# A change to a kernel

A Trainium2 kernel in raw Bass. Each change is traced through the code before it is run; then its result is given, and at the end why.

## The inputs

From the reference program:

~~~python
D_MODEL = 1024
BATCH = 1
SEQ = 512
DEPTH = 1
CTX_LEN = 256
GRID_W = 64
EPS = 1e-6
MIX_WIDTH = D_MODEL
GLA_WIDTH = MIX_WIDTH // 2
DIFF_WIDTH = MIX_WIDTH - GLA_WIDTH
GLA_HEADS = 4
GLA_DV = GLA_WIDTH // GLA_HEADS
GLA_DK = GLA_DV // 2
GLA_QK = GLA_HEADS * GLA_DK
GLA_GATE_RANK = 16
GLA_GATE_NORM = 16.0
GLA_CHUNK = 64
DIFF_HEADS = 4
DIFF_DV = DIFF_WIDTH // DIFF_HEADS
DIFF_DH = DIFF_DV // 2
ROPE_BASE = 10000.0
ROPE_AXIS_DIM = DIFF_DH // 2
Q_BLOCK = 128
FFN_HIDDEN = ((8 * D_MODEL // 3 + 255) // 256) * 256
IN_SIZES = (GLA_QK, GLA_QK, GLA_WIDTH, GLA_WIDTH, 2 * GLA_GATE_RANK, DIFF_WIDTH, DIFF_WIDTH, DIFF_WIDTH)
W_IN_COLS = sum(IN_SIZES)
POOL_WINDOWS = (2, 4, 8, 16)
N_POOL_GROUPS = len(POOL_WINDOWS)
POOL_GROUP_DIM = D_MODEL // 8
POOL_W = N_POOL_GROUPS * POOL_GROUP_DIM
FOX_HEADS = 8
FOX_HEAD_DIM = 64
FOX_W = FOX_HEADS * FOX_HEAD_DIM
OFF_POOL = 0
OFF_Q = OFF_POOL + POOL_W
OFF_K = OFF_Q + FOX_W
OFF_V = OFF_K + FOX_W
OFF_F = OFF_V + FOX_W
def setup_inputs(seed=0):
    out = dict(first_inputs(seed))
    for name, value in second_inputs(seed + 1).items():
        if name != "x":
            out[name + "_2"] = value
    return out
def setup_inputs(seed=0):
    import zlib
    import numpy as np
    out = dict(_drawn_inputs(seed))
    spreads = {}
    factors = {'b_mod': 3.4,
     'norm1_g': 7.922,
     'gla_gate_bias': 7.413,
     'gla_norm_g': 8.0,
     'diff_q_norm_g': 8.0,
     'diff_k_norm_g': 8.0,
     'diff_lambda_q': 7.992,
     'diff_lambda_k': 7.442,
     'diff_norm_g': 64.0,
     'norm2_g': 7.656,
     'conv_b_2': 64.0,
     'mix_pre_g_2': 8.0,
     'mix_post_g_2': 8.0,
     'b_forget_2': 4.08,
     'pool_scale_2': 8.0,
     'w_fox_br_2': 2.722,
     'xa_pre_g_2': 8.0,
     'xa_post_g_2': 26.093,
     'mem_g_2': 8.0,
     'ffn_pre_g_2': 8.0,
     'ffn_post_g_2': 28.455}
    for name, (base, spread) in spreads.items():
        noise = np.random.default_rng([zlib.crc32(name.encode()), seed]).standard_normal(out[name].shape)
        drawn = base * np.exp(spread * noise) if base else spread * noise
        out[name] = __import__('jax').numpy.asarray(drawn.astype(out[name].dtype))
    for name, factor in factors.items():
        out[name] = (out[name] * factor).astype(out[name].dtype)
    return out
~~~

## The kernel

This version passes the check below. Parts that the changes do not touch are left out, as marked.

~~~python
import itertools
import math
from collections import namedtuple
from contextlib import ExitStack
import numpy as np
import concourse.bass as bass
from concourse import mybir
F32 = mybir.dt.float32
F32R = mybir.dt.float32r
U8 = mybir.dt.uint8
ALU = mybir.AluOpType
ACT = mybir.ActivationFunctionType
AX = mybir.AxisListType
D = 1024
S = 512
# ... lines 16 to 22 left out
VECS = [("norm1_g", 8), ("norm2_g", 8), ("mix_pre_g_2", 8), ("mix_post_g_2", 8), ("xa_pre_g_2", 8),
        ("xa_post_g_2", 8), ("mem_g_2", 8), ("ffn_pre_g_2", 8), ("ffn_post_g_2", 8), ("b_mod", 48),
# ... lines 25 to 27 left out
VCOL = {}
_at = 0
for _n, _c in VECS:
# ... lines 31 to 36 stand in the diff
        plan.append((key, w, c0, cn, k0, nk, raw))
    def mt(key, w, c0, nk, cn=128):
        for k0 in range(0, nk, 8):
            add(key + (k0,), w, c0, cn, k0, min(8, nk - k0))
    def tok(key, w, c0):
        for k0 in range(0, 8, 2):
            add(key + (k0,), w, c0, 512, k0, 2)
    tok(("gv",), "w_in", 512)
    mt(("gd",), "w_in", 1536, 8, 32)
    for i in range(2):
        mt(("gk", i), "w_in", 256 + 128 * i, 8)
    tok(("dv",), "w_in", 2592)
    for i in range(4):
        mt(("dk", i), "w_in", 2080 + 128 * i, 8)
    for i in range(2):
        mt(("gq", i), "w_in", 128 * i, 8)
    for i in range(4):
        mt(("gr", i), "w_in", 1024 + 128 * i, 8)
    for i in range(4):
        mt(("dq", i), "w_in", 1568 + 128 * i, 8)
    for m in range(8):
        mt(("wo", m), "w_out", 128 * m, 8)
# ... lines 59 to 72 left out
    for i in range(4):
        mt(("zu", i), "w_in_2", 128 * i, 8)
    for m in range(8):
        mt(("gp", m), "w_in_2", 2056 + 128 * m, 8)
        if m == 0:
            add(("pw",), "pool_w_2", 0, 128, 0, 4)
        mt(("pb", m), "w_pool_br_2", 128 * m, 4)
    for m in range(8):
        mt(("gf", m), "w_in_2", 3080 + 128 * m, 8)
    for m in range(8):
        mt(("fb", m), "w_fox_br_2", 128 * m, 4)
    for m in range(8):
        mt(("mo", m), "w_mix_out_2", 128 * m, 8)
    for m in range(4):
        mt(("mk", m), "w_xkv_2", 128 * m, 8)
    tok(("mv",), "w_xkv_2", 512)
    tok(("xq",), "w_xq_2", 0)
    for m in range(8):
        mt(("xo", m), "w_xo_2", 128 * m, 4)
    for half in range(2):
        if half == 0:
            tok(("f2w",), "w_up_2", (0, FF))
        for j in range(11 * half + (0 if half else 2), 11 * half + 11):
            mt(("f2g", j), "w_up_2", 128 * j, 8)
            mt(("f2u", j), "w_up_2", FF + 128 * j, 8)
# ... lines 98 to 103 stand in the diff
        self.e = e
        self.met = {}
    def wait_ge(self, sem, value):
        if value > self.met.get(id(sem), 0):
            self.met[id(sem)] = value
            self.e.wait_ge(sem, value)
Sems = namedtuple("Sems", [
    "cc", "vec", "cm", "x", "const", "out",
    "hi", "lo_v", "lo_g", "used",
    "act", "dve",
# ... lines 114 to 120 stand in the diff
    "hnq", "hnt", "hnc", "hns", "hng", "hnv", "hno",
    "lsub", "lexp", "lmul", "lp", "lat", "hop", "hosq", "hov", "mg", "rsilu",
    "kqh", "kql", "fqh", "fql", "cbp", "cbs", "sc", "mx", "ng", "ex", "drec", "dnl", "dw", "fst", "pwv", "pwg",
# ... lines 124 to 128 left out
class Order:
    def __init__(self, names):
        self.value = {n: i + 1 for i, n in enumerate(names)}
    def __getitem__(self, name):
        return self.value[name]
JOBS = (["ctx", "x"] + [f"dk{i}{p}" for i in range(4) for p in "xc"] + ["h0", "h1", "dq0", "dq1", "dq2", "dq3",
        "h2", "h3", "d0", "d1", "d2", "d3", "norm2", "mixpre", "mem", "mixpost", "xapre", "xapost", "ffnpre", "ffnpost"])
def build(nc, ap, out):
# ... lines 137 to 142 stand in the diff
            return ctx.enter_context(nc.semaphore(name))
        def place(name, shape, dt, at):
            with ExitStack() as own:
                own.enter_context(nc.sbuf_tensor(name + "_at", [128, at // 4], F32))
                return own.enter_context(nc.sbuf_tensor(name, [128] + list(shape), dt))
        KB = 1024
        o = 4
        def fix(name, shape, dt=F32):
            nonlocal o
            n = int(np.prod(shape)) * (1 if dt == U8 else 4)
# ... lines 153 to 155 left out
        vec = fix("vec", [NV])
        ident = fix("ident", [128])
        ones = fix("ones", [128])
# ... lines 159 to 166 left out
        modv = fix("modv", [48, 2])
        gsv = fix("gsv", [4, 8])
        small = fix("small", [64])
# ... lines 170 to 174 left out
        R = [fix(f"R{i}", [512]) for i in range(2)]
        tmp = [fix(f"tmp{i}", [512]) for i in range(4)]
        XT0 = o
        xT = fix("xT", [8, 512])
# ... lines 179 to 183 left out
        pall = ctx.enter_context(nc.psum_tensor("pall", [128, 4096], F32))
        def work(name, shape, dt, kb):
            assert kb * KB + int(np.prod(shape)) * 4 <= WN, (name, kb, WN / KB)
            return place(name, shape, dt, W0 + int(kb * KB))
        def over_x(name, shape, kb):
            return place(name, shape, F32, XT0 + kb * KB)
        def bank(b, n=512, c=0):
            return pall[:, 512 * b + c:512 * b + c + n]
        def v(name, i=0, n=1):
            c = VCOL[name][0] + i
            return vec[:, c:c + n]
        def f(a):
            return a.bitcast(F32)
        def win(a):
            return a.rearrange("p (w t) -> p w t", t=128)
# ... lines 199 to 213 stand in the diff
        hcl = work("hcl", [8, 256], F32R, 40)
        Kd = work("Kd", [4, 768], F32, 48)
        Vd = work("Vd", [6, 512], F32, 60)
# ... lines 217 to 227 left out
        S_ = work("S_", [2, 2, 4, 128], F32, 40)
# ... lines 229 to 233 left out
        AT = work("AT", [2, 512], F32, 122)
        Kh = [work(f"Kh{i}", [768], F32R, a) for i, a in enumerate((94, 72))]
        Kl = [work(f"Kl{i}", [768], F32R, a + 3) for i, a in enumerate((94, 72))]
        Qh = [work(f"Qh{i}", [512], F32R, a + 6) for i, a in enumerate((94, 72))]
        Ql = [work(f"Ql{i}", [512], F32R, a + 8) for i, a in enumerate((94, 72))]
# ... lines 239 to 241 left out
        PT = [work(f"PT{i}", [6, 128], F32, a) for i, a in enumerate((88, 91, 44))]
        acc = work("acc", [512], F32, 124)
# ... lines 244 to 265 left out
        cb = [work(f"cb{i}", [512], F32, 118 + 2 * i) for i in range(2)] + [R[1], tmp[3]]
# ... lines 267 to 288 left out
        MT = [work(f"MT{i}", [2, 128], F32, 20 + i) for i in range(3)]
# ... lines 290 to 295 left out
        s_m = [sem(f"s_m{i}") for i in range(14)]
# ... lines 297 to 300 left out
        offs = [0]
        for (_, _, _, cn, _, nk, _) in plan:
            offs.append(offs[-1] + 128 * cn * nk)
        on_pool = {1, 2} | set(range(J[("dk", 2, 0)], J[("wo", 0, 0)] + 1))
        lo_count = [sum((i in on_pool) == (j in on_pool) for i in range(j + 1)) for j in range(len(plan))]
        def lo_done(j):
            return (s.lo_g if j in on_pool else s.lo_v), lo_count[j]
        def cols(j):
            return plan[j][3] * plan[j][5]
        NORMS = ([("A", i) for i in range(16)] + [("n2", i) for i in range(8)] + [("mixpre", i) for i in range(8)]
                 + [("mem", i) for i in range(8)] + [("xapre", i) for i in range(8)] + [("ffnpre", i) for i in range(8)])
        nt_at = Order(NORMS)
        by_pool = {(n, i) for n in ("mixpre", "xapre", "ffnpre") for i in range(1, 8, 2)}
        ml_at = Order([n for n in NORMS if n not in by_pool])
# ... lines 315 to 326 stand in the diff
        fills = []
        for half in range(2):
            fills += [("f1w", i) for i in range(4)] if half == 0 else []
# ... lines 330 to 335 left out
        at = {n: i % 8 for i, n in enumerate(fills)}
# ... lines 337 to 340 left out
        for i, n in enumerate(p[:2] for p in parts if p[2] == 0):
# ... lines 342 to 346 left out
        at |= {n: i % 8 for i, n in enumerate(fills)}
# ... lines 348 to 354 left out
        at |= {n: i % 8 for i, n in enumerate(fills)}
# ... lines 356 to 372 left out
        block = ctx.enter_context(nc.Block())
        @block.sync
        def _(e):
            w = Waits(e)
            def load(j):
                if j >= 4:
# ... lines 379 to 400 stand in the diff
                e.dma_start(out[:, k, :], xT[:, k, :]).then_inc(s.out, 16)
            w.wait_ge(s.out, 128)
        @block.scalar
        def _(e):
# ... lines 405 to 407 left out
            made = [0]
            def use_exp():
                if table[0] != "exp":
# ... lines 411 to 417 stand in the diff
                    made[0] = j + 1
            def used(key):
                w.wait_ge(s.used, J[key] + 1)
            def root(name, m, n, dim):
                k = job[name]
                r = R[k % 2][:, 0:n]
                use_exp()
                w.wait_ge(s.p_sum, k)
                e.activation(r, m, ACT.Ln, bias=eps, scale=1.0 / dim).then_inc(s.act, 1)
# ... lines 427 to 430 left out
                e.activation(W[:, 0:n], r, ACT.Square, scale=math.sqrt(0.5 / dim)).then_inc(s.root, 1)
            def square_of(g, k, x):
                if k == 0:
                    e.activation(acc[:, :], x, ACT.Square).then_inc(s.sqa, 1)
                    return
                if k > 3 and k < 7:
                    w.wait_ge(s.sqadd, 6 * g + k - 3)
# ... lines 438 to 479 stand in the diff
                    e.dma_start(mraw[i % 4][:, :], ap["wmod"][16 + i]).then_inc(s_m[4 + i % 4], 16)
            def gate(i):
# ... lines 482 to 484 left out
                e.activation(G1[:, :], bank(2, 768), ACT.Identity, bias=v("gla_gate_bias", 2 * z + hp)).then_inc(s.g1, 1)
# ... lines 486 to 491 left out
                e.activation(G2[:, :], G2[:, :], ACT.Ln, bias=1.0).then_inc(s.gl, 1)
            w.wait_ge(s.mt, nt_at["A", 14])
# ... lines 494 to 504 left out
            e.activation(small[:, 4:6], bank(6, 2), ACT.Exp).then_inc(s.lam_a, 1)
# ... lines 506 to 520 left out
            w.wait_ge(s.g_const, 3)
# ... lines 522 to 536 left out
            def key_squares(i):
                b = 2 * (i % 2)
                used(("dk", i, 0))
                if i:
                    w.wait_ge(s.p_sum, job[f"dk{i - 1}x"])
                e.activation(tmp[0][:, :], bank(b), ACT.Square).then_inc(s.hnq, 1)
                if i:
                    w.wait_ge(s.p_sum, job[f"dk{i - 1}c"])
                e.activation(tmp[1][:, 0:256], bank(b + 1, 256), ACT.Square).then_inc(s.hnq, 1)
# ... lines 546 to 589 left out
            def out_square(h):
# ... lines 591 to 594 left out
                e.activation(tmp[1][:, :], bank(4 + h % 2), ACT.Square).then_inc(s.hosq, 1)
# ... lines 596 to 598 left out
            def query_square(i):
                used(("dq", i, 0))
                w.wait_ge(s.p_sum, job[f"dq{i - 1}" if i else "dk3x"])
                e.activation(tmp[0][:, :], bank(i % 3), ACT.Square).then_inc(s.hnq, 1)
# ... lines 603 to 622 left out
            e.activation(rS[:, :, :], rS[:, :, :], ACT.Silu).then_inc(s.rsilu, 1)
# ... lines 624 to 671 left out
            for n in range(20):
# ... lines 673 to 679 left out
                if n < 16:
                    for c in (1, 0):
# ... lines 682 to 685 left out
                        e.activation(EB[n % 3][c][:, :], bank(b, 768), ACT.Exp, bias=sd[:, col + 1:col + 2], scale=SC,
                                     accum_out=sd[:, col + 2:col + 3]).then_inc(s.ex, 1)
# ... lines 688 to 722 left out
            def split_norm(name, h_, bias=None):
                for k in range(8):
                    w.wait_ge(s.mt, nt_at[name, k])
                    if bias is None:
                        e.activation(h_[:, k, :], tmp[k % 4][:, :], ACT.Copy).then_inc(s.mh, 1)
                    else:
                        e.activation(h_[:, k, :], tmp[k % 4][:, :], ACT.Identity, bias=bias(k)).then_inc(s.mh, 1)
            split_norm("n2", h2h, lambda k: modv[:, 24 + k, 0:1])
            for half in range(2):
                for jj in range(11 * half, 11 * half + 11):
# ... lines 733 to 742 left out
                    e.activation(tmp[jj % 2][:, :], ffn_bank("f1w", ("f1g", "f1u"), 0, jj), ACT.Silu).then_inc(s.sil, 1)
# ... lines 744 to 769 left out
            e.activation(tmp[0][0:8, :], bank(at["zf"])[0:8, :], ACT.Identity, bias=v("b_forget_2")[0:8, :]).then_inc(s.zfb, 1)
# ... lines 771 to 776 left out
            e.activation(tmp[1][0:8, :], tmp[1][0:8, :], ACT.Ln, bias=1.0).then_inc(s.zfl, 1)
# ... lines 778 to 815 left out
            def fox_sums(h):
# ... lines 817 to 821 left out
                e.activation(cb[h % 4][:, :], bank(4 if h == 1 else 5), ACT.Copy).then_inc(s.cbs, 1)
# ... lines 823 to 835 left out
            for t in range(18):
# ... lines 837 to 841 left out
                if t < 16:
                    for i in (2 * t, 2 * t + 1):
# ... lines 844 to 848 left out
                        e.activation(p, p, ACT.Exp, bias=sd[:, c + 1:c + 2], accum_out=sd[:, c + 2:c + 3]).then_inc(s.ex, 1)
                for n, (g, m, k) in enumerate(todo):
# ... lines 851 to 864 left out
            e.dma_start(memT[:, :, :], ap["mem"]).then_inc(s.cm, 16)
            for m in range(8):
                hi(J[("fb", m, 0)] + 2)
# ... lines 868 to 874 stand in the diff
                    e.activation(meh[:, m - 1, :], merged[:, m - 1, :], ACT.Copy).then_inc(s.meh, 1)
            w.wait_ge(s.gadd, 8)
            e.activation(meh[:, 7, :], merged[:, 7, :], ACT.Copy).then_inc(s.meh, 1)
            def mem_part(i):
                w.wait_ge(s.mt, nt_at["mem", i])
# ... lines 880 to 893 left out
            def mem_key(i):
                used(("mk", i, 0))
# ... lines 896 to 902 stand in the diff
            root("mixpost", bank(at["mixpost"]), 512, D)
            for k in range(8):
# ... lines 905 to 910 left out
            for k in range(8):
                w.wait_ge(s.mt, nt_at["xapre", k])
# ... lines 913 to 923 left out
            for n in range(20):
# ... lines 925 to 929 left out
                if n < 16:
# ... lines 931 to 933 left out
                    e.activation(Pm[n % 4][:, :], bank(n % 3, 256), ACT.Exp, bias=sd[:, c + 1:c + 2], scale=SM,
                                 accum_out=sd[:, c + 2:c + 3]).then_inc(s.ex, 1)
# ... lines 936 to 946 left out
            def conv(i, b, col):
# ... lines 948 to 951 left out
                e.activation(tmp[i % 4][:, :], b, ACT.Identity, bias=v("conv_b_2", col), scale=v("conv_w_2", 88 + col)).then_inc(s.ca, 1)
# ... lines 953 to 987 left out
        def _(e):
            w = Waits(e)
# ... lines 990 to 996 stand in the diff
                        e.tensor_tensor(wlo[j % 3][:, 0:n], raw[j % 4][:, 0:n], f(whi[j % 3][:, 0:n]),
                                        ALU.subtract).then_inc(s.lo_v, 1)
                    made[0] = j + 1
            def used(key):
                w.wait_ge(s.used, J[key] + 1)
            def newton(name, m, n, dim):
                k = job[name]
                r = R[k % 2][:, 0:n]
                w.wait_ge(s.root, k)
                e.scalar_tensor_tensor(W[:, 0:n], m, EPS * dim, W[:, 0:n], ALU.add, ALU.mult).then_inc(s.rsum, 1)
                w.wait_ge(s.rsum, k)
                e.scalar_tensor_tensor(r, W[:, 0:n], 1.5, r, ALU.subtract, ALU.mult, reverse0=True).then_inc(s.rstd, 1)
            def inv(name, n=512):
                w.wait_ge(s.rstd, job[name])
                return R[job[name] % 2][:, 0:n]
            def add_square(g, k):
                if 1 <= k <= 6:
# ... lines 1014 to 1039 stand in the diff
                w.wait_ge(s.ml, i - 3)
                w.wait_ge(s.p_sum, job["x"])
                e.scalar_tensor_tensor(tmp[i % 4][:, 0:n], (cmT if c else xT)[:, k, :], gsv[:, c, k:k + 1],
                                       inv("ctx" if c else "x", n), ALU.mult, ALU.mult).then_inc(s.mt, 1)
            def first_rest(i):
                k, c = i // 2, i % 2
                n = 256 if c else 512
                w.wait_ge(s.mh, nt_at["A", i])
# ... lines 1048 to 1057 stand in the diff
                    r = mraw[i % 4][:, :]
                    e.tensor_tensor_reduce(r, r, cbx[:, :], 1.0, 0.0, ALU.mult, ALU.add,
                                           accum_out=modv[:, 16 + i, 0:1]).then_inc(s.md, 1)
            def gate(i):
# ... lines 1062 to 1066 left out
                e.scalar_tensor_tensor(G2[:, :], G2[:, :], -0.0625, G1[:, :], ALU.mult, ALU.add).then_inc(s.dve, 1)
                w.wait_ge(s.dve, d())
                last = win(Fc[:, z, hp, :])[:, :, 127]
                if z == 0:
                    e.tensor_tensor_scan(Fc[:, 0, hp, :], rmask[:, :], G2[:, :], 0.0, ALU.mult, ALU.add).then_inc(s.dve, 1)
                    w.wait_ge(s.dve, d())
                    e.tensor_copy(totb[:, 0, hp, :], last).then_inc(s.tot, 1)
                else:
# ... lines 1075 to 1078 left out
                    e.tensor_tensor_scan(Fc[:, 1, hp, :], rmask[:, :], G1[:, :], 0.0, ALU.mult, ALU.add).then_inc(s.dve, 1)
                    w.wait_ge(s.dve, d())
                    e.tensor_tensor(totb[:, 1, hp, :], last, win(G2[:, :])[:, :, 127], ALU.add).then_inc(s.tot, 1)
# ... lines 1082 to 1084 left out
            e.tensor_tensor(small[:, 2:4], v("lam_q", 0, 2), v("lam_k", 0, 2), ALU.mult).then_inc(s.lam_v, 1)
            w.wait_ge(s.lam_a, 1)
            e.tensor_tensor(small[:, 6:7], small[:, 5:6], small[:, 4:5], ALU.subtract).then_inc(s.dve, 1)
            w.wait_ge(s.dve, d())
            e.tensor_scalar(small[:, 7:8], small[:, 6:7], -LAM_INIT, None, ALU.add).then_inc(s.lam_v, 1)
# ... lines 1090 to 1096 left out
            def key_gap(hp):
                w.wait_ge(s.md, 32)
# ... lines 1099 to 1132 left out
            def state(i):
# ... lines 1134 to 1139 left out
                for k in range(1, 5):
                    to = own if k == 1 else S_[:, z, hp, order[k + 1], :]
                    frm = own if k <= 2 else S_[:, z, hp, order[k], :]
                    add = bank(6, 128, 128 * k) if k < 4 else bank(7, 128)
                    w.wait_ge(s.stv, 5 * i + k)
                    e.scalar_tensor_tensor(to, frm, dect[:, z, hp, order[k]:order[k] + 1], add, ALU.mult,
                                           ALU.add).then_inc(s.stv, 1)
# ... lines 1147 to 1180 left out
            def level_scores(n):
                hp, lev = n // 8, n % 8
                for sub in range(2):
                    src, dst = win(bank(6 + sub)), win(AT[:, sub, :])
# ... lines 1185 to 1189 left out
                    else:
                        w.wait_ge(s.g_const, 3)
                        w.wait_ge(s.lat, 2 * (n - 1) + sub + 1)
                        m = lmask[:, lev - 1, :].unsqueeze(1).to_broadcast([128, 4, 128])
                        e.copy_predicated(dst, m, src).then_inc(s.lat, 1)
# ... lines 1195 to 1212 left out
            for n in range(16):
# ... lines 1214 to 1217 left out
                if n == 9:
                    out_norm(0)
                    w.wait_ge(s.const, CONST)
                    e.tensor_tensor(modv[:, 16:48, 0], modv[:, 16:48, 0], v("b_mod", 16, 32), ALU.add).then_inc(s.mod2, 1)
# ... lines 1222 to 1468 left out
            for m in range(8):
# ... lines 1470 to 1473 left out
                for i in ((), (0,), (1,), (2,), (3,), (4,), (5, 6), (7,))[m]:
# ... lines 1475 to 1478 left out
                    e.scalar_tensor_tensor(t, memT[:, i, :], v("mem_g_2", i), r, ALU.mult, ALU.mult).then_inc(s.mt, 1)
                    w.wait_ge(s.mh, nt_at["mem", i])
                    e.tensor_tensor(MNl[:, i, :], t, f(MNh[:, i, :]), ALU.subtract).then_inc(s.ml, 1)
            def post(g, name, gain, mid=None):
                for k in range(8):
# ... lines 1484 to 1487 left out
                    if k % 3:
                        w.wait_ge(s.yn, post0[g] + k + 1)
                        e.tensor_tensor(xT[:, k, :], xT[:, k, :], y1[:, k, :], ALU.add).then_inc(s.xw, 1)
# ... lines 1491 to 1536 left out
            def conv(i, b, col):
                t = tmp[i % 4][:, :]
                w.wait_ge(s.ca, i + 1)
                e.scalar_tensor_tensor(t[:, 1:512], b[:, 0:511], v("conv_w_2", 44 + col), t[:, 1:512], ALU.mult,
                                       ALU.add).then_inc(s.dve, 1)
                w.wait_ge(s.dve, d())
                e.scalar_tensor_tensor(t[:, 2:512], b[:, 0:510], v("conv_w_2", col), t[:, 2:512], ALU.mult,
                                       ALU.add).then_inc(s.cv, 1)
            for half in range(2):
# ... lines 1546 to 1560 left out
                for m in range(8):
                    lo(J[("f2d", half, m, 8)] + 2)
                    if half:
                        used(("f2d", 1, m, 8))
                        w.wait_ge(s.y, 16 + m + 1)
                        e.tensor_tensor(y1[:, m, :], y1[:, m, :], bank(at["f2d", 1, m]), ALU.add).then_inc(s.yn, 1)
# ... lines 1567 to 1570 left out
        def _(e):
            w = Waits(e)
            def lo(j):
                w.wait_ge(s.hi, j + 1)
                n = cols(j)
# ... lines 1576 to 1586 stand in the diff
            e.tensor_copy(lmask[:, :, :], lmf[:, :, :]).then_inc(s.g_const, 1)
            def rotated(i, dst):
                w.wait_ge(s.hns, i + 1)
# ... lines 1590 to 1592 left out
                e.tensor_tensor(dst, tmp[2][:, :], tmp[3][:, :], ALU.add).then_inc(s.hno, 1)
# ... lines 1594 to 1644 left out
            def add_y(g, y0):
                for k in range(0, 8, 3):
                    w.wait_ge(s.yn, y0 + k + 1)
                    e.tensor_tensor(xT[:, k, :], xT[:, k, :], y1[:, k, :], ALU.add).then_inc(s.xg, 1)
# ... lines 1649 to 1655 left out
            for m in range(8):
                w.wait_ge(s.mr, 8 + m + 1)
                e.tensor_tensor(merged[:, m, :], merged[:, m, :], tmp[m % 2][:, :], ALU.add).then_inc(s.gadd, 1)
# ... lines 1659 to 1669 left out
        def _(e):
            w = Waits(e)
            freed = {b: [] for b in range(8)}
            def fill(b):
                for sem_, value in freed[b]:
                    w.wait_ge(sem_, value)
# ... lines 1676 to 1679 left out
            def gemm(keys, outs, ready, nk=8, between=None):
                k = 0
                for key in keys:
                    j = J[key]
                    a, b = unit(j)
                    for kk in range(plan[j][5]):
                        ready(k)
                        for o_, xh, xl in outs:
                            e.matmul(o_, a[:, kk, :], xh(k), start=(k == 0), stop=False)
                            e.matmul(o_, a[:, kk, :], xl(k), start=False, stop=False)
                            mm = e.matmul(o_, b[:, kk, :], xh(k), start=False, stop=(k == nk - 1))
                        k += 1
                        if kk == plan[j][5] - 1:
                            mm.then_inc(s.used, 1)
                        if between and k == 4:
                            between()
            def wide(name, banks, xh, xl, ready):
                for k in range(8):
# ... lines 1698 to 1700 left out
                    for i, o_ in enumerate(banks):
# ... lines 1702 to 1706 left out
                        mm = e.matmul(bank(o_), b[:, k % 2, c], xh(k), start=False, stop=(k == 7))
                    if k % 2:
                        mm.then_inc(s.used, 1)
            def tokens(name, k, banks, xh, xl, ready):
                j = J[(name, k)]
                a, b = unit(j)
                for kk in range(2):
                    for i, o_ in enumerate(banks):
# ... lines 1715 to 1718 left out
                        e.matmul(bank(o_), h_, a[:, kk, :], start=(k + kk == 0), stop=False)
                        e.matmul(bank(o_), h_, b[:, kk, :], start=False, stop=False)
                        mm = e.matmul(bank(o_), l_, a[:, kk, :], start=False, stop=(k + kk == 7))
# ... lines 1722 to 1740 stand in the diff
                w.wait_ge(s.ml, ml_at["A", 2 * k + (i > 3)])
            def rows(a, c):
                return lambda k, i: a[:, k, 128 * i:128 * i + 128] if i < 4 else c[:, k, 128 * i - 512:128 * i - 384]
# ... lines 1744 to 1759 left out
            e.matmul(bank(6, 2), ones[:, :], small[:, 2:4], start=True, stop=True).then_inc(s.lam_p, 1)
# ... lines 1761 to 1786 left out
            def key_sums(i):
# ... lines 1788 to 1790 left out
                e.matmul(bank(4), bones[:, :], tmp[0][:, :], start=True, stop=True).then_inc(s.p_sum, 1)
                w.wait_ge(s.hnq, 2 * i + 2)
                e.matmul(bank(5, 256), bones[:, :], tmp[1][:, 0:256], start=True, stop=True).then_inc(s.p_sum, 1)
                freed[4] = [(s.rsum, job[f"dk{i}x"])]
                freed[5] = [(s.rsum, job[f"dk{i}c"])]
            def state(i):
# ... lines 1797 to 1800 left out
                for k, win_ in enumerate(windows[z][:5]):
                    to = bank(6, 128, 128 * k) if k < 4 else bank(7, 128)
                    for sub in range(2):
                        h = 2 * hp + sub
                        mm = e.matmul(to[64 * sub:64 * sub + 64, :], ktok[z][:, k, hp, 64 * sub:64 * sub + 64],
                                      Vg[:, win_, 128 * h:128 * h + 128], start=True, stop=True)
                mm.then_inc(s.up, 1)
# ... lines 1808 to 1827 left out
            def level(n):
# ... lines 1829 to 1838 left out
                for k in range(4):
                    c = slice(128 * k, 128 * k + 128)
                    for sub in range(2):
                        p = slice(64 * sub, 64 * sub + 64)
                        mm = e.matmul(bank(6 + sub, 128, 128 * k), lh[p, c], rh[p, c], start=True, stop=True)
                        if k == 3:
                            mm.then_inc(s.lp, 1)
                for sub in range(2):
                    freed[6 + sub] = [(s.lat, 2 * n + sub + 1)]
            def head_out(h):
# ... lines 1849 to 1855 left out
                for k in range(4):
# ... lines 1857 to 1860 left out
                    mm = e.matmul(to, S_[p, 1, hp, k, :], qin[p, 1, hp, c], start=False, stop=True)
                mm.then_inc(s.hop, 1)
                freed[b] = [(s.hov, h + 1)]
            def sums(name, came, value, mat, src, b):
                fill(b)
                w.wait_ge(came, value)
                e.matmul(bank(b), mat[:, :], src[:, :], start=True, stop=True).then_inc(s.p_sum, 1)
# ... lines 1868 to 1902 left out
            for n in range(21):
# ... lines 1904 to 1914 left out
                if n < 16:
                    i, h, qt = diff_units[n]
                    qs = slice(128 * qt, 128 * qt + 128)
                    for c in (1, 0):
# ... lines 1919 to 1923 left out
                        q0, q1 = Qh[h % 2][p, qs], Ql[h % 2][p, qs]
                        for c0, c1 in ((0, 512), (512, 768)):
# ... lines 1926 to 1928 left out
                            mm = e.matmul(to, q1, Kh[h % 2][p, c0:c1], start=False, stop=True)
                        mm.then_inc(s.sc, 1)
                        freed[b] = freed[b + 1] = [(s.mx, 2 * n + 2 - c), (s.ex, 2 * n + 2 - c)]
                if 0 <= n - 4 < 16:
# ... lines 1933 to 1939 left out
                    for k in range(6):
                        mm = e.matmul(bank(b)[:, qs], Vd[:, k, 128 * h:128 * h + 128], PT[i % 3][:, k, :],
# ... lines 1942 to 2001 left out
            for i in range(4):
# ... lines 2003 to 2005 left out
                if i == 0:
# ... lines 2007 to 2009 left out
                    for qt in range(4):
                        mm = e.matmul(bank(b, 8, 8 * qt), cT[0:8, 128 * qt:128 * qt + 128], ident[0:8, 0:8], start=True, stop=True)
# ... lines 2012 to 2020 left out
            for i in range(4):
# ... lines 2022 to 2026 left out
                mm = e.matmul(bank(b), wl[:, i, :], plh[:, i, :], start=False, stop=True)
                mm.then_inc(s.used if i == 3 else s.pm, 1)
                freed[b] = [(s.pme, i + 1)]
            def part(g, m, k0):
# ... lines 2031 to 2035 left out
                for k in range(k0, k0 + 4):
# ... lines 2037 to 2040 left out
                    mm = e.matmul(bank(b), c[:, k, :], xh[:, k, :], start=False, stop=(k == nk - 1))
# ... lines 2042 to 2077 left out
            def fox_out(t):
# ... lines 2079 to 2084 left out
                for k in range(qt + 1):
                    for sub in range(2):
                        mm = e.matmul(bank(b)[64 * sub:64 * sub + 64, 128 * qt:128 * qt + 128],
# ... lines 2088 to 2114 left out
            def mem_sums(i0):
# ... lines 2116 to 2118 left out
                for i in (i0, i0 + 1):
                    w.wait_ge(s.sq, 16 + i + 1)
                    mm = e.matmul(bank(b, 256), ones[:, :], mtile[i % 2][:, :], start=(i == 0), stop=(i == 7))
# ... lines 2122 to 2151 left out
            def x_square_sums(g, name, b, mid=None):
                fill(b)
                for k in range(8):
                    w.wait_ge(s.sq, 24 + 8 * g + k + 1)
                    mm = e.matmul(bank(b), ones[:, :], tmp[k % 4][:, :], start=(k == 0), stop=(k == 7))
# ... lines 2157 to 2168 left out
            for n in range(20):
# ... lines 2170 to 2189 left out
                if 0 <= n - 4 < 16:
# ... lines 2191 to 2197 left out
                    for k in range(2):
                        mm = e.matmul(bank(b)[:, qs], Vm[:, k, 128 * h:128 * h + 128], MT[i % 3][:, k, :],
# ... lines 2200 to 2265 left out
def layouts(inp):
    a = {}
    g = lambda n: np.asarray(inp[n])
    vec = np.zeros((128, NV), np.float32)
# ... lines 2270 to 2321 left out
~~~

## The check

Each version is built for the chip and then run in the instruction-level simulator with its race detector on. The run must end, and the outputs must be finite and agree with the reference within bounds. A version can fail by a data race, a semaphore race, a deadlock, NaN or inf, wrong values, a read of memory that it has not written, or a refusal by the build. The simulator fills memory that was never written with NaN and refuses most reads of bytes that still belong to an earlier tile.

## Change 1, to the kernel above

~~~diff
--- before.py
+++ after.py
@@ -31,6 +31,7 @@
     VCOL[_n] = (_at, _c)
     _at += _c
 NV = _at
+MODS = [8 * j + k for k in range(8) for j in (1, 0)]
 def weight_plan():
     plan = []
     def add(key, w, c0, cn, k0, nk, raw=False):
@@ -98,6 +99,8 @@
         for m in range(8):
             for k0, nk in ((0, 8), (8, 3)):
                 add(("f2d", half, m, k0), "w_down_2", 128 * m, 128, 11 * half + k0, nk)
+    for m in MODS:
+        mt(("mod", m), "w_mod", 128 * m, 8)
     return plan
 class Waits:
     def __init__(self, e):
@@ -114,7 +117,7 @@
     "p_sum", "root", "rsum", "rstd",
     "sq", "p_sq", "sqa", "sqadd",
     "mt", "mh", "ml", "mlg",
-    "g_const", "p_cb", "cb", "g_prod", "a_prod", "dot", "md", "mod2",
+    "g_const", "p_cb", "cb", "mdp", "mdv", "sqs", "md", "mod2",
     "vg", "dn", "gq", "lam_v", "lam_p", "lam_a",
     "gp", "g1", "gl", "tot", "dec",
     "kds", "kde", "kdm", "kt", "ktk", "up", "stv", "qis", "qie", "qin",
@@ -137,6 +140,7 @@
     ctx = ExitStack()
     plan = weight_plan()
     J = {p[0]: j for j, p in enumerate(plan)}
+    NU = len(plan) - len(MODS)
     job = Order(JOBS)
     with ctx:
         def sem(name):
@@ -199,15 +203,14 @@
         eps = small[:, 0:1]
         nlam = small[:, 7:8]
         crow = work("crow", [2, 1024], F32, 88)
-        cbc = work("cbc", [1024], F32, 102)
+        cols_c = small[:, 8:24].rearrange("p (k c) -> p k c", c=2)
+        acc_c = work("acc_c", [256], F32, 104)
         cbx = work("cbx", [1024], F32, 106)
         lmf = work("lmf", [NLEV, 128], F32, 64)
         rmask = work("rmask", [768], F32, 117)
         cmT = work("cmT", [8, 256], F32, 48)
-        mod1 = [work(f"mod1_{i}", [1024], F32, a) for i, a in enumerate(list(range(0, 48, 4)) + [56, 60])]
+        mod1 = [work(f"mod1_{i}", [8, 128], F32, a) for i, a in enumerate(list(range(0, 32, 4)) + [56, 60] + list(range(68, 88, 4)) + [96])]
         mraw = [over_x(f"mraw{i}", [1024], 4 * i) for i in range(4)]
-        prod = [work(f"prod{i}", [1024], F32, 72 + 4 * i) for i in range(2)]
-        junk = [work(f"junk{i}", [1024], F32, 80 + 4 * i) for i in range(2)]
         hxh = work("hxh", [8, 512], F32R, 0)
         hxl = work("hxl", [8, 512], F32R, 16)
         hch = work("hch", [8, 256], F32R, 32)
@@ -315,12 +318,11 @@
         mlg_at = Order([n for n in NORMS if n in by_pool])
         def norm_done(name, i):
             return (s.mlg, mlg_at[name, i]) if (name, i) in by_pool else (s.ml, ml_at[name, i])
-        pooled = [m for m in range(10) if m % 4]
-        DOTS = []
-        for g in range(4):
-            DOTS += [(m, 0) for m in range(4 * g, 4 * g + 4)]
-            DOTS += [(m, 1) for m in range(4 * g, 4 * g + 4) if m not in pooled]
-        dot_at = Order(DOTS)
+        def psum_mod(m, n=1):
+            a = bank(7 if m % 8 < 4 else 6, 32).rearrange("p (m c) -> p m c", c=2)
+            return a[:, m:m + n, :]
+        def adds(q):
+            return 7 * (q // 8) + q % 8
         DOTS2 = {("gv", 2): (0, 3), ("gv", 4): (3, 6), ("gv", 6): (6, 9), ("gd", 0): (9, 12), ("gk", 0, 0): (12, 15),
                  ("gk", 1, 0): (15, 18), ("dv", 0): (18, 21), ("dv", 2): (21, 24), ("dv", 4): (24, 27),
                  ("dv", 6): (27, 32)}
@@ -379,22 +381,22 @@
                     w.wait_ge(*lo_done(j - 4))
                 src = ap["weights"][offs[j]:offs[j + 1]].rearrange("(p n) -> p n", p=128)
                 e.dma_start(raw[j % 4][:, 0:cols(j)], src).then_inc(s_raw[j % 4], 16)
-            for m in range(16):
-                if m == 14:
-                    w.wait_ge(s.dot, dot_at[0, 1])
-                if m == 15:
-                    w.wait_ge(s.dot, dot_at[1, 0])
-                    w.wait_ge(s.g_prod, 1)
-                e.dma_start(mod1[m % 14][:, :], ap["wmod"][m]).then_inc(s_m[m % 14], 16)
-                if m == 6:
+            for n in range(16):
+                w.wait_ge(s.mdp, n - 13)
+                j = NU + n
+                src = ap["weights"][offs[j]:offs[j + 1]].rearrange("(p k c) -> p k c", p=128, c=128)
+                e.dma_start(mod1[n][:, :, :], src).then_inc(s_m[n % 14], 16)
+                if n == 5:
                     e.dma_start(cmT[:, :, :], ap["ctx"]).then_inc(s.cm, 16)
-                if m == 12:
+                if n == 8:
                     e.dma_start(xT[:, :, :], ap["x"]).then_inc(s.x, 16)
-            for j in range(4):
+                if n == 12:
+                    load(0)
+            for j in range(1, 4):
                 load(j)
             for dst, name in consts:
                 e.dma_start(dst, ap[name]).then_inc(s.const, 16)
-            for j in range(4, len(plan)):
+            for j in range(4, NU):
                 load(j)
             for k in range(8):
                 w.wait_ge(*x_done(2, k))
@@ -411,7 +413,7 @@
                     e.preload_act_table_set("natural_log_exp_and_others")
                     table[0] = "exp"
             def hi(upto):
-                for j in range(made[0], min(upto + 1, len(plan))):
+                for j in range(made[0], min(upto + 1, NU)):
                     w.wait_ge(s_raw[j % 4], 16 * (j // 4 + 1))
                     w.wait_ge(s.used, j - 2)
                     e.activation(whi[j % 3][:, 0:cols(j)], raw[j % 4][:, 0:cols(j)], ACT.Copy).then_inc(s.hi, 1)
@@ -438,42 +440,30 @@
                 e.activation(tmp[3 if k == 7 else (k - 1) % 3][:, :], x, ACT.Square).then_inc(s.sqa, 1)
             e.dma_start(crow[0:1, :, :], ap["cc"]).then_inc(s.cc, 16)
             e.dma_start(vec[:, :], ap["vec"]).then_inc(s.vec, 16)
-            for i, dst in enumerate((cbx, cbc)):
-                for j in range(2):
-                    w.wait_ge(s.p_cb, 2 * i + j + 1)
-                    e.activation(dst[:, 512 * j:512 * j + 512], bank(2 * i + j), ACT.Silu).then_inc(s.cb, 1)
-            def pooled_dot(i):
-                p = prod[i % 2][:, :]
-                w.wait_ge(s.g_prod, i + 1)
-                e.activation(p, p, ACT.Copy, accum_out=modv[:, pooled[i], 1:2]).then_inc(s.a_prod, 1)
-            def squares(q0, n, src):
-                for q in range(q0, q0 + 8):
-                    was = q - 4
-                    if was == 7:
-                        w.wait_ge(s.p_sum, job["ctx"])
-                    elif was >= 0:
-                        w.wait_ge(s.p_sq, 7 * (was // 8) + was % 8 + 1)
-                    e.activation(tmp[q % 4][:, 0:n], src[:, q - q0, :], ACT.Square).then_inc(s.sq, 1)
-            for i in range(3):
-                pooled_dot(i)
-            w.wait_ge(s.cm, 16)
-            squares(0, 256, cmT)
-            for i in range(3, 6):
-                pooled_dot(i)
-            w.wait_ge(s.x, 16)
-            squares(8, 512, xT)
-            for i in range(6, len(pooled)):
-                pooled_dot(i)
+            w.wait_ge(s.p_cb, 1)
+            e.activation(small[:, 8:24], bank(6, 16), ACT.Silu).then_inc(s.cb, 1)
+            for j in range(2):
+                w.wait_ge(s.p_cb, 2 + j)
+                e.activation(cbx[:, 512 * j:512 * j + 512], bank(2 + j), ACT.Silu).then_inc(s.cb, 1)
+            for q in range(16):
+                n, src, first = (256, cmT, acc_c) if q < 8 else (512, xT, acc)
+                if q % 8 == 0:
+                    w.wait_ge(*((s.cm, 16) if q == 0 else (s.x, 16)))
+                elif q >= 4:
+                    w.wait_ge(s.sqs, adds(q - 4))
+                dst = tmp[q % 4] if q % 8 else first
+                e.activation(dst[:, 0:n], src[:, q % 8, :], ACT.Square).then_inc(s.sq, 1)
             w.wait_ge(s.g_const, 1)
             root("ctx", bank(4, 256), 256, D)
             root("x", bank(5), 512, D)
-            hi(2)
             for i in range(16):
                 k, ctx_ = i // 2, i % 2
                 n = 256 if ctx_ else 512
                 dst = (hch if ctx_ else hxh)[:, k, :]
                 w.wait_ge(s.mt, nt_at["A", i])
                 e.activation(dst, tmp[i % 4][:, 0:n], ACT.Identity, bias=modv[:, k, ctx_:ctx_ + 1]).then_inc(s.mh, 1)
+                if i in (1, 3, 7):
+                    hi(i // 3)
             def load_mods(i0, i1):
                 for i in range(i0, min(i1, 32)):
                     w.wait_ge(s.md, i - 3)
@@ -868,7 +858,7 @@
                 if m >= 4:
                     w.wait_ge(s.cm, 32)
                     for i in (2 * m - 8, 2 * m - 7):
-                        w.wait_ge(s.p_sq, 14 + i - 1)
+                        w.wait_ge(s.p_sq, i - 1)
                         e.activation(mtile[i % 2][:, :], memT[:, i, :], ACT.Square).then_inc(s.sq, 1)
                 if m:
                     w.wait_ge(s.gadd, m)
@@ -896,7 +886,7 @@
                 e.activation(Kmh[:, i, :], bank(at["mk", i], 256), ACT.Copy).then_inc(s.meh, 1)
             def post_square(g, k):
                 w.wait_ge(*x_done(g, k))
-                w.wait_ge(s.p_sq, 21 + 7 * g + k - 3)
+                w.wait_ge(s.p_sq, 7 + 7 * g + k - 3)
                 if k < 4 and k > 0:
                     w.wait_ge(s.sqadd, 6 * (g + 2) + 6)
                 e.activation(tmp[k % 4][:, :], xT[:, k, :], ACT.Square).then_inc(s.sq, 1)
@@ -990,7 +980,7 @@
             d = itertools.count(1).__next__
             made = [0]
             def lo(upto):
-                for j in range(made[0], min(upto + 1, len(plan))):
+                for j in range(made[0], min(upto + 1, NU)):
                     if j not in on_pool:
                         w.wait_ge(s.hi, j + 1)
                         n = cols(j)
@@ -1014,26 +1004,26 @@
                     w.wait_ge(s.sqa, 8 * g + k + 1)
                     w.wait_ge(s.sqadd, 6 * g + k - 1)
                     e.tensor_tensor(acc[:, :], acc[:, :], tmp[(k - 1) % 3][:, :], ALU.add).then_inc(s.sqadd, 1)
-            for i, (m, c) in enumerate(DOTS):
-                w.wait_ge(s_m[m % 14], 16 * (m // 14 + 1))
-                w.wait_ge(s.cb, 4 if c else 2)
-                w.wait_ge(s.dot, i - 1)
-                e.tensor_tensor_reduce(junk[i % 2][:, :], mod1[m % 14][:, :], (cbc if c else cbx)[:, :], 1.0, 0.0, ALU.mult,
-                                       ALU.add, accum_out=modv[:, m, c:c + 1]).then_inc(s.dot, 1)
+            for q in range(16):
+                if q % 8:
+                    n, sum_ = (256, acc_c) if q < 8 else (512, acc)
+                    w.wait_ge(s.sq, q + 1)
+                    w.wait_ge(s.sqs, adds(q) - 1)
+                    e.tensor_tensor(sum_[:, 0:n], sum_[:, 0:n], tmp[q % 4][:, 0:n], ALU.add).then_inc(s.sqs, 1)
             newton("ctx", bank(4, 256), 256, D)
             newton("x", bank(5), 512, D)
-            w.wait_ge(s.dot, len(DOTS))
-            w.wait_ge(s.a_prod, len(pooled))
-            w.wait_ge(s.vec, 16)
-            e.tensor_tensor(modv[:, 0:16, :], modv[:, 0:16, :], v("b_mod", 0, 16).unsqueeze(2).to_broadcast([128, 16, 2]),
-                            ALU.add).then_inc(s.dve, 1)
-            w.wait_ge(s.dve, d())
-            for c in range(2):
-                e.scalar_tensor_tensor(gsv[:, c, :], modv[:, 8:16, c], 1.0, v("norm1_g", 0, 8), ALU.add,
-                                       ALU.mult).then_inc(s.dve, 1)
-            d()
-            w.wait_ge(s.dve, d())
-            lo(2)
+            def first_mods(k):
+                w.wait_ge(s.mdp, 2 * k + 8)
+                w.wait_ge(s.vec, 16)
+                for m in (8 + k, k):
+                    bias = v("b_mod", m, 4).unsqueeze(2).to_broadcast([128, 4, 2])
+                    e.tensor_tensor(modv[:, m:m + 4, :], psum_mod(m, 4), bias, ALU.add).then_inc(s.mdv, 1)
+                w.wait_ge(s.mdv, k // 2 + 2)
+                for c in range(2):
+                    e.scalar_tensor_tensor(gsv[:, c, k:k + 4], modv[:, 8 + k:12 + k, c], 1.0, v("norm1_g", k, 4), ALU.add,
+                                           ALU.mult).then_inc(s.dve, 1)
+                d()
+                w.wait_ge(s.dve, d())
             def first_norm(i):
                 k, c = i // 2, i % 2
                 n = 256 if c else 512
@@ -1048,10 +1038,16 @@
                 e.scalar_tensor_tensor((hcl if c else hxl)[:, k, :], tmp[i % 4][:, 0:n], modv[:, k, c:c + 1],
                                        f((hch if c else hxh)[:, k, :]), ALU.add, ALU.subtract).then_inc(s.ml, 1)
             for i in range(16):
+                if i % 8 == 0:
+                    first_mods(i // 2)
                 first_norm(i)
                 if i:
                     first_rest(i - 1)
+                if i == 2:
+                    lo(0)
             first_rest(15)
+            lo(2)
+            w.wait_ge(s.cb, 3)
             def dots2(key):
                 for i in range(*DOTS2[key]):
                     w.wait_ge(s_m[4 + i % 4], 16 * (i // 4 + 2))
@@ -1576,11 +1572,6 @@
                 e.tensor_tensor(wlo[j % 3][:, 0:n], raw[j % 4][:, 0:n], f(whi[j % 3][:, 0:n]), ALU.subtract).then_inc(s.lo_g, 1)
             e.memset(eps, EPS).then_inc(s.g_const, 1)
             e.memset(ones[:, :], 1.0).then_inc(s.g_const, 1)
-            w.wait_ge(s.cb, 4)
-            for i, m in enumerate(pooled):
-                w.wait_ge(s_m[m], 16)
-                w.wait_ge(s.a_prod, i - 1)
-                e.tensor_tensor(prod[i % 2][:, :], mod1[m][:, :], cbc[:, :], ALU.mult).then_inc(s.g_prod, 1)
             lo(1)
             lo(2)
             w.wait_ge(s.const, CONST)
@@ -1722,19 +1713,27 @@
                 mm.then_inc(s.used, 1)
             w.wait_ge(s.cc, 16)
             w.wait_ge(s.g_const, 2)
-            for i in range(2):
-                for j in range(2):
-                    e.matmul(bank(2 * i + j), ones[0:1, :], crow[0:1, i, 512 * j:512 * j + 512], start=True,
-                             stop=True).then_inc(s.p_cb, 1)
-            for b in range(4):
-                freed[b] = [(s.cb, b + 1)]
-            for q in range(16):
-                n = 256 if q < 8 else 512
-                w.wait_ge(s.sq, q + 1)
-                mm = e.matmul(bank(4 + q // 8, n), ones[:, :], tmp[q % 4][:, 0:n], start=(q % 8 == 0), stop=(q % 8 == 7))
-                mm.then_inc(s.p_sum if q % 8 == 7 else s.p_sq, 1)
+            for k in range(8):
+                for i in range(2):
+                    mm = e.matmul(bank(6, 1, 2 * k + i), crow[0:1, i, 128 * k:128 * k + 128], ones[0:1, 0:1], start=True, stop=True)
+            mm.then_inc(s.p_cb, 1)
+            for j in range(2):
+                e.matmul(bank(2 + j), ones[0:1, :], crow[0:1, 0, 512 * j:512 * j + 512], start=True,
+                         stop=True).then_inc(s.p_cb, 1)
+            w.wait_ge(s.cb, 1)
+            for n, m in enumerate(MODS):
+                if n in (9, 13):
+                    b, size, value, sum_ = (4, 256, 7, acc_c) if n == 9 else (5, 512, 14, acc)
+                    w.wait_ge(s.sqs, value)
+                    e.matmul(bank(b, size), ones[:, :], sum_[:, 0:size], start=True, stop=True).then_inc(s.p_sum, 1)
+                w.wait_ge(s_m[n % 14], 16 * (n // 14 + 1))
+                for k in range(8):
+                    mm = e.matmul(psum_mod(m)[:, 0, :], mod1[n][:, k, :], cols_c[:, k, :], start=(k == 0), stop=(k == 7))
+                mm.then_inc(s.mdp, 1)
+            freed[2] = freed[3] = [(s.cb, 3)]
             freed[4] = [(s.rsum, job["ctx"])]
             freed[5] = [(s.rsum, job["x"])]
+            freed[6] = freed[7] = [(s.mdv, 4)]
             def x_ready(k):
                 w.wait_ge(s.ml, ml_at["A", 2 * k])
             def xc_ready(k, i=5):
~~~

### Trace

1. The hunks, in order.
- `MODS` = 8,0,9,1,…,15,7; 16 `mod` units are appended to the plan, and `NU` bounds `load`, `hi` and `lo`.
- Sems: `mdp`, `mdv`, `sqs` replace `g_prod`, `a_prod`, `dot`.
- Tiles: `cols_c` = `small[:, 8:24]`; `acc_c` at 104 KB; 16 `mod1` tiles at 0–28, 56, 60, 68–84 and 96 KB.
- `psum_mod`: banks 7 and 6, columns 0..31; `adds`.
- Sync: 16 mod loads on `s_m[n % 14]`, earlier `load(0)`.
- Scalar: Silu of bank 6 into `small`, Silu of banks 2 and 3 into `cbx`, new squares, `hi` inside the norm loop.
- `p_sq` offsets drop by 14.
- Vector: `sqs` adds, `first_mods`, `lo(0)`, `lo(2)`, a wait on `cb` 3.
- Pool: the products and their waits are removed.
- PE: column matmuls into bank 6, mod matmuls, single sum matmuls, new `freed`.

2. Space. `mod1` tiles are 4 KB each. Occupied ranges in KB: 0–32, `cmT` 48–56, 56–64, `lmf` from 64, 68–88, `crow` 88–96, 96–100, `acc_c` 104–105, `cbx` 106–110, `rmask` 117–120, `acc` 124–126. `NLEV` is left out; before the change `lmf` had room up to 72, now up to 68, which holds for `NLEV` ≤ 8. `lev - 1` with `lev` < 8 indexes 7 levels, 3.5 KB, inside that room.

3. Shared `s_m`. Loads 14 and 15 reuse `s_m[0]` and `s_m[1]`. `w.wait_ge(s.mdp, n - 13)` gives `mdp` ≥ 1 and ≥ 2. Those follow the PE's waits for 16 on the same semaphores, so the value 32 has one meaning. `dots2` still finds 16 on `s_m[4..7]` from loads 4..7.

4. Squares and adds. `adds(q)`: q=1..7 give 1..7, q=9..15 give 8..14. Slot reuse on scalar: q=5 waits `sqs` ≥ 1 (tmp1, read by q=1); q=9 waits `adds(5)` = 5; q=12 waits `adds(8)` = 7, covering q=4, the last reader of tmp0; q=15 waits `adds(11)` = 10. The vector waits `sq` ≥ q+1, which also covers the first square into `acc_c` or `acc`. PE waits 7 and 14 match. `sq` still totals 16. `p_sq` lost 14 increments, and 14+i−1 → i−1 and 21 → 7 agree with that.

5. Deadlock check. PE at n=9 needs `sqs` 7, which needs `cm` (issued after load 5). At n=13 it needs `x` (issued after load 8). Sync waits only at n=14 and 15, on `mdp` 1 and 2. `hi(i // 3)` at i=1,3,7 is `hi(0)`, `hi(1)`, `hi(2)`. The vector's `lo(0)` at i=2 needs `hi` ≥ 1, which the scalar issues after `mt` for i=1, already signalled. No cycle appears.

6. `mod1` against `hxh`/`hxl` (0–32 KB). Does `hxh[:, k]` overwrite a tile still being read? `mod1[0..7]` are done at `mdp` 8, and `first_mods(0)` waits `mdp` ≥ 8 before the first `mt`. `hch` and `hcl` at 32–48 KB overlap no `mod1` tile. Tiles 8..15 finish at `mdp` 16, awaited by `first_mods(4)`.

7. Bank assignment. m%8<4 goes to bank 7: n=0..7 (m=8,0,…,11,3). n=8..15 go to bank 6. `first_mods(0)` reads bank 7 columns 16..23 and 0..7 after `mdp` 8, while PE writes banks 6, 4 and 5. `first_mods(4)` reads bank 6 after `mdp` 16. The first mod matmul follows `w.wait_ge(s.cb, 1)`, so the Silu read of bank 6 is over. Banks 2 and 3 are each read after their own matmul (`p_cb` 2, 3). Each group of eight matmuls completes before the next `start=True`, which clears bits and leaves data, so earlier columns survive. `mdv` waits are 2 and 4, and `freed[6]`, `freed[7]` use 4.

8. `dve` counter. Each `first_mods` increments `dve` twice and calls `d()` twice, then waits on the second value: 2, then 4. Scalar's bias `modv[:, k]` is behind `mt`, which follows the `mdv` wait. The `ml` waits in `first_norm` cover the tmp slots; the first tmp0 write follows `rstd` and `p_sum` for "x", hence `sqs` 14.

9. Values. The column matmul gives `crow[0, i, 128k+p]` at partition p, column 2k+i, matching `cols_c[p, k, c]`; i=0 was `cbx`, c=0, as before. `mod1[n][:, k, :]` is the `mt` layout with K on partitions. The Trainium skill, "TensorE: Matmul & The Clock Gate", gives `lhsT.T @ rhs`, so the output partition is the w_mod column. The diff leaves `layouts` unchanged and its packing of "w_mod" is left out. Operands are F32 on both sides, as in the `lam_p` matmul with two columns; the one-column output is 4-byte aligned. `small[:, 8:24]` overlaps none of the printed uses of columns 0..7.

10. Waits removed from Pool. Gone are `cb` ≥ 4, `s_m[m]` and `a_prod`. What did they order? `lo(1)` now waits only on `hi` ≥ 2, and writes `wlo[1]`, whose placement is left out. `hi` itself moved: `hi(0)` follows `mt` at i=1, so `mdp` ≥ 8 only; `hi(2)` follows `mt` at i=7, still before `first_mods(4)`. If `whi`, `wlo` or `raw` lay over tiles 8..15 there would be a race; those lines are left out, and they fall among the `fix` tiles or unprinted work tiles. After `lo(2)` Pool waits `const` and copies `lmf`, which step 2 keeps clear of `mod1`.

11. The last scalar writes and later readers. `dots2` reads `cbx` after the new `cb` ≥ 3. `crow` was formerly released through `cb` 4; its readers finish at `p_cb` 3, which the scalar and then the vector observe. `freed[0]` and `freed[1]` are now empty, and nothing uses banks 0 and 1 earlier. `mraw` over `xT` is gated by unchanged lines. `Vd` at 60 KB and `Kd` at 48 KB are written after PE `used` increments, and the Trainium skill, "PSUM — Partial Sum Buffer", states that matmuls complete in program order, so these come after all mod matmuls.

12. Bank 6 reads at two times. Is the later `bank(6, 2)` matmul for `lam_p` safe against `first_mods(4)`? The gemms before it wait `ml` for i up to 15, which follows `mdv` 4.

13. Weighing. No printed line shows a fault: counts, slots, banks and layouts close. The riskiest new access is the vector's read of `psum_mod` in bank 7 while PE still runs mod matmuls, closed by `w.wait_ge(s.mdp, 2 * k + 8)` together with the split `7 if m % 8 < 4 else 6`. Remaining risk lies in the placement of `whi`/`wlo` and the packing in `layouts`, both left out. The version is expected to pass.

Verdict before the run: it passes the check (chance of passing: 73 in 100).

### Result

The version passed the check. It also gave the right result on a Trainium2 chip.

## Why change 1 passed

A near version failed with a data race:

~~~text
PsumBankConflict: PSUM bank conflict (core 0): DVE READ(pall) and the earlier PE WRITE(pall) both use PSUM bank 7, partitions 0-31, and nothing orders them: the earlier instruction is PE instruction #141 and engine DVE is only synchronized with PE instructions through #124.
Prior Instruction I-6242 :  PE Matmult wait:S[s_m1]>=32 out=[dt.float32@pall_set+3598:[[4096, 128], [1, 2]]] in=[dt.float32@small_set+8:[[64, 128], [1, 2]], dt.float32@mod1_15_set:[[1024, 128], [1, 128]]] start_tensor_calc=True stop_tensor_calc=False tile_size=(128, 128) tile_position=(0, 0) 
[cut]
~~~

From that version to this one:

~~~diff
--- before.py
+++ after.py
@@ -319,5 +319,7 @@
         def norm_done(name, i):
             return (s.mlg, mlg_at[name, i]) if (name, i) in by_pool else (s.ml, ml_at[name, i])
-        psum_mod = bank(7, 32).rearrange("p (m c) -> p m c", c=2)
+        def psum_mod(m, n=1):
+            a = bank(7 if m % 8 < 4 else 6, 32).rearrange("p (m c) -> p m c", c=2)
+            return a[:, m:m + n, :]
         def adds(q):
             return 7 * (q // 8) + q % 8
@@ -1016,5 +1018,5 @@
                 for m in (8 + k, k):
                     bias = v("b_mod", m, 4).unsqueeze(2).to_broadcast([128, 4, 2])
-                    e.tensor_tensor(modv[:, m:m + 4, :], psum_mod[:, m:m + 4, :], bias, ALU.add).then_inc(s.mdv, 1)
+                    e.tensor_tensor(modv[:, m:m + 4, :], psum_mod(m, 4), bias, ALU.add).then_inc(s.mdv, 1)
                 w.wait_ge(s.mdv, k // 2 + 2)
                 for c in range(2):
@@ -1727,10 +1729,10 @@
                 w.wait_ge(s_m[n % 14], 16 * (n // 14 + 1))
                 for k in range(8):
-                    mm = e.matmul(psum_mod[:, m, :], mod1[n][:, k, :], cols_c[:, k, :], start=(k == 0), stop=(k == 7))
+                    mm = e.matmul(psum_mod(m)[:, 0, :], mod1[n][:, k, :], cols_c[:, k, :], start=(k == 0), stop=(k == 7))
                 mm.then_inc(s.mdp, 1)
             freed[2] = freed[3] = [(s.cb, 3)]
             freed[4] = [(s.rsum, job["ctx"])]
             freed[5] = [(s.rsum, job["x"])]
-            freed[7] = [(s.mdv, 4)]
+            freed[6] = freed[7] = [(s.mdv, 4)]
             def x_ready(k):
                 w.wait_ge(s.ml, ml_at["A", 2 * k])
~~~

The change makes TensorE write sixteen pairs of modulation columns into PSUM while VectorE already reads the first half. `first_mods(0)` itself waits only for `s.mdp` ≥ 8. The `newton("x", ...)` before it also stands behind the sum matmul issued just ahead of n = 13, which is matmul #124 when the printed matmuls are counted, so the matmuls for n = 13..15 can still be running. The deciding rule is in the Trainium skill, "PSUM — Partial Sum Buffer": two engines on the same bank and quadrant collide even at different columns, so the guard goes by bank.

The line that keeps it right is `bank(7 if m % 8 < 4 else 6, 32)`. With `MODS` = 8,0,9,1,…, n = 0..7 (m = 8..11 and 0..3) land in bank 7, and n = 8..15 land in bank 6. `first_mods(0)` reads bank 7 alone, and `first_mods(4)` reads bank 6 after `mdp` 16. The `ml` waits of the gemms before them, which follow `mdv` 4, hold later writes of either bank.

The near version kept everything in `bank(7, 32)`. Its message names a PE write to bank 7 from `mod1_15` under `s_m1` ≥ 32, which is n = 15, m = 7; offset 3598 = 7·512 + 14. The DVE read is cut from the message; it is the one in `first_mods(0)`, since `first_mods(4)` waits for `mdp` 16, and its columns 16..23 and 0..7 do not include 14..15. Message and skill page agree. The split version also ran correctly on a chip.

The trace in hindsight. The forecast was right. Step 7 decided it, and step 13 named the bank split that the near version lacked. Step 4's "q=12 waits `adds(8)` = 7, covering q=4, the last reader of tmp0" holds, but step 11's "nothing uses banks 0 and 1 earlier" and step 9's "overlaps none of the printed uses" cover printed lines only. Step 7's "while PE writes banks 6, 4 and 5" and step 10's "so `mdp` ≥ 8 only" are false in detail: `newton("x", ...)` on the vector engine and `root("x", ...)` on the scalar engine come first, so both sums and the matmuls up to n = 12 are complete and only n = 13..15, in bank 6, can still run. Neither slip changes the verdict. Steps 2 (`NLEV` inferred), 9 (packing in `layouts`), 10 (placement of `whi`, `wlo`, `raw`) and 12 (gemms before `lam_p`) rested on left-out lines; the passing check and the chip result settle those doubts for the run made.

To carry over. When one engine starts reading a PSUM result in parts while TensorE still writes the rest, list the bank of every matmul issued after the semaphore value that the reader waits for. Disjoint columns do not separate them; the early part needs its own bank or quadrant, or the read and the remaining writes must be ordered, for example by a wait for the last write.
